# A change to a kernel

A Trainium2 kernel in Tile. Each change is traced through the code before it is run; then its result is given, and at the end why.

## The inputs

From the reference program:

~~~python
D_MODEL = 1024
BATCH = 1
SEQ = 1024
DEPTH = 1
DEC_BATCH = 1
DEC_SEQ = 256
PAST_LEN = 128
N_MIXERS = 2
CONV_WIDTH = 3
MLSTM_HEADS = 8
QK_DIM = D_MODEL // (2 * MLSTM_HEADS)
V_DIM = D_MODEL // MLSTM_HEADS
QK_W = MLSTM_HEADS * QK_DIM
MLSTM_PROJ = 2 * QK_W + 2 * D_MODEL + 4 * MLSTM_HEADS
CHUNK = 128
D_FF = -(-8 * D_MODEL // (3 * 256)) * 256
EPS = 1e-6
kernel_name = "hybrid_conv_mlstm_bidir_encoder"
_drawn_inputs = setup_inputs
def setup_inputs(seed: int = 0) -> dict:
    key = jax.random.key(seed)
    ks = jax.random.split(key, 16)
    n_conv = (DEPTH + N_MIXERS - 1) // N_MIXERS
    n_ml = DEPTH // N_MIXERS
    H = MLSTM_HEADS
    nrm = lambda k, s, scale: jax.random.normal(k, s, jnp.float32) * scale
    gb = jax.random.normal(ks[7], (n_ml, 4 * H), jnp.float32)
    gate_offset = jnp.concatenate([jnp.zeros((H,)), 3.0 * jnp.ones((H,)),
                                   jnp.zeros((H,)), 3.0 * jnp.ones((H,))]).astype(jnp.float32)
    return {
        "x_prompt": nrm(ks[0], (BATCH, SEQ, D_MODEL), 1.0),
        "x_sample": nrm(ks[1], (DEC_BATCH, DEC_SEQ, D_MODEL), 1.0),
        "norms": 1.0 + nrm(ks[2], (DEPTH, 4, D_MODEL), 0.05),
        "conv_w_in": nrm(ks[3], (n_conv, D_MODEL, 3 * D_MODEL), D_MODEL ** -0.5),
        "conv_w": nrm(ks[4], (n_conv, CONV_WIDTH, D_MODEL), CONV_WIDTH ** -0.5),
        "conv_w_out": nrm(ks[5], (n_conv, D_MODEL, D_MODEL), D_MODEL ** -0.5),
        "mlstm_w_in": nrm(ks[6], (n_ml, D_MODEL, MLSTM_PROJ), D_MODEL ** -0.5),
        "mlstm_b_gate": gate_offset + 0.3 * gb,
        "mlstm_norm": 1.0 + nrm(ks[8], (n_ml, D_MODEL), 0.05),
        "mlstm_w_out": nrm(ks[9], (n_ml, D_MODEL, D_MODEL), D_MODEL ** -0.5),
        "ffn_w_in": nrm(ks[10], (DEPTH, D_MODEL, 2 * D_FF), D_MODEL ** -0.5),
        "ffn_w_out": nrm(ks[11], (DEPTH, D_FF, D_MODEL), D_FF ** -0.5),
    }
def setup_inputs(seed=0):
    import zlib
    import numpy as np
    out = dict(_drawn_inputs(seed))
    spreads = {}
    factors = {}
    for name, (base, spread) in spreads.items():
        noise = np.random.default_rng([zlib.crc32(name.encode()), seed]).standard_normal(out[name].shape)
        drawn = base * np.exp(spread * noise) if base else spread * noise
        out[name] = __import__('jax').numpy.asarray(drawn.astype(out[name].dtype))
    for name, factor in factors.items():
        out[name] = (out[name] * factor).astype(out[name].dtype)
    return out
~~~

## The kernel

This version passes the check below.

~~~python
from contextlib import ExitStack
import concourse.bass as bass
import concourse.tile as tile
from concourse import mybir
from concourse._compat import with_exitstack
from concourse.masks import make_identity
F32 = mybir.dt.float32
F32R = mybir.dt.float32r
AF = mybir.ActivationFunctionType
ALU = mybir.AluOpType
P = 128
D = 1024
KD = D // P
H = D // 2
SEQ_P, SEQ_S = 1024, 256
T = SEQ_P + SEQ_S
NT = T // P
F = 2816
KF = F // P
EPS = 1e-6
CH = [(0, 512), (512, 512), (1024, 256)]
GROUPS = [[2 * j, 2 * j + 1] for j in range(9)] + [[18, 19, 20, 21]]
@with_exitstack
def encoder_kernel(ctx: ExitStack, tc: tile.TileContext, xT, x, g0T, gB, cwT, w1, w2, w3, w4, out_p, out_s):
    nc = tc.nc
    PS = bass.MemoryType.PSUM
    const = ctx.enter_context(tc.tile_pool(name="const", bufs=1))
    tmp = ctx.enter_context(tc.tile_pool(name="tmp", bufs=3))
    raws = ctx.enter_context(tc.tile_pool(name="raws", bufs=2))
    ring = ctx.enter_context(tc.tile_pool(name="ring", bufs=3))
    big = ctx.enter_context(tc.tile_pool(name="big", bufs=1))
    ps = ctx.enter_context(tc.tile_pool(name="ps", bufs=8, space=PS))
    dram = ctx.enter_context(tc.tile_pool(name="dram", bufs=1, space=bass.MemoryType.DRAM))
    g0 = const.tile([P, KD], F32, tag="g0", name="g0")
    nc.scalar.dma_start(g0, g0T)
    cw = const.tile([P, 3, KD], F32, tag="cw", name="cw")
    nc.scalar.dma_start(cw, cwT)
    ident = const.tile([P, P], F32, tag="ident", name="ident")
    make_identity(nc, ident)
    nhalf = const.tile([P, 4], F32, tag="nhalf", name="nhalf")
    nc.vector.memset(nhalf, -0.5)
    x1d = dram.tile([NT, P, D], F32, tag="x1d", name="x1d")
    def f32(ap):
        return ap.bitcast(F32)
    def split(hi, lo, src):
        nc.scalar.activation(hi, src, AF.Copy)
        nc.vector.tensor_tensor(out=lo, in0=src, in1=f32(hi), op=ALU.subtract)
    def new_ps(name):
        return ps.tile([P, 512], F32, tag="mm", name=name)
    order = []
    for d in range(KD):
        order += [("w1", s * KD + d) for s in (1, 2, 0)]
    order += [("w2", k) for k in range(KD)]
    for f in range(KF):
        order += [("w3", f), ("w3", KF + f)]
        for grp in GROUPS:
            if f == min(grp[-1] + 1, KF - 1):
                order += [("w4", k) for k in grp]
    pos = {key: i for i, key in enumerate(order)}
    srcs = {"w1": w1, "w2": w2, "w3": w3, "w4": w4}
    raw_tiles, w_tiles, home = {}, {}, {}
    state = {"raw": 0, "split": 0}
    def load_raw(i, pieces=1):
        kind, a = order[i]
        r = raws.tile([P, D], F32, tag="raw", name=f"raw{i}")
        raw_tiles[i] = r
        n = D // pieces
        for p in range(pieces):
            nc.sync.dma_start(r[:, p * n : (p + 1) * n], srcs[kind][a][:, p * n : (p + 1) * n])
            yield
    def ensure(i, pieces=1):
        i = min(i, len(order) - 1)
        while state["raw"] <= min(i + 1, len(order) - 1):
            for _ in load_raw(state["raw"]):
                pass
            state["raw"] += 1
        while state["split"] <= i:
            s = state["split"]
            if order[s] in home:
                hi, lo = home[order[s]](s)
            else:
                hi = ring.tile([P, D], F32R, tag="wh", name=f"wh{s}")
                lo = ring.tile([P, D], F32R, tag="wl", name=f"wl{s}")
            r = raw_tiles.pop(s)
            n = D // pieces
            for p in range(pieces):
                sl = slice(p * n, (p + 1) * n)
                split(hi[:, sl], lo[:, sl], r[:, sl])
            w_tiles[s] = (hi, lo)
            state["split"] += 1
    def mm_feat(outs, wt, xs):
        hi, lo = wt
        for k in range(KD):
            sl = slice(k * P, (k + 1) * P)
            for j, (w, part) in enumerate(((hi, 0), (hi, 1), (lo, 0))):
                for o, c, n in outs:
                    nc.tensor.matmul(
                        o[:, :n], w[:, sl], xs(c, k, part),
                        start=k == 0 and j == 0, stop=k == KD - 1 and j == 2,
                    )
    def mm_tok(outs, xs, wts):
        for k, (hi, lo) in enumerate(wts):
            for j, (part, w) in enumerate(((0, hi), (0, lo), (1, hi))):
                for h, o in enumerate(outs):
                    nc.tensor.matmul(
                        o, xs(k, part), w[:, h * H : (h + 1) * H],
                        start=k == 0 and j == 0, stop=k == len(wts) - 1 and j == 2,
                    )
    def rstd(dst, sums, n):
        nc.vector.tensor_scalar(out=dst, in0=sums, scalar1=1.0 / D, scalar2=EPS, op0=ALU.mult, op1=ALU.add)
        nc.gpsimd.tensor_tensor(out=dst, in0=dst, in1=nhalf[:, :n], op=ALU.pow)
    def small(n, name):
        return tmp.tile([P, 4], F32, tag="small", name=name, bufs=8)[:, :n]
    def bigtile(c, part, dt, name):
        return big.tile([P, KD, CH[c][1]], dt, tag=f"b{part}{c}", name=name)
    z = {}
    with tc.tile_pool(name="ph1", bufs=1) as ph:
        ones = ph.tile([P, P], F32, tag="ones", name="ones")
        nc.vector.memset(ones, 1.0)
        UW = T + 4
        u = ph.tile([P, UW], F32, tag="u", name="u")
        for col in (0, SEQ_P + 1, SEQ_P + 2, UW - 1):
            nc.vector.memset(u[:, col : col + 1], 0.0)
        r1 = ph.tile([P, T], F32, tag="r1", name="r1")
        r2 = ph.tile([P, T], F32, tag="r2", name="r2")
        def u_off(t):
            return 1 + t if t < SEQ_P else 3 + t
        xts, h1 = [], []
        def load_x(c, k0, k1):
            t0, n = CH[c]
            if k0 == 0:
                xts.append(bigtile(c, "h", F32, f"xt{c}"))
            nc.sync.dma_start(xts[c][:, k0:k1], xT[k0:k1, :, t0 : t0 + n].rearrange("k p t -> p k t"))
        first = load_raw(0, 2)
        next(first)
        load_x(0, 0, 1)
        load_x(0, 1, 2)
        next(first, None)
        load_x(0, 2, 4)
        load_x(0, 4, 6)
        load_x(0, 6, 8)
        next(first, None)
        state["raw"] = 1
        def split_x(c):
            n = CH[c][1]
            hh = ph.tile([P, KD, n], F32R, tag=f"hh{c}", name=f"hh{c}")
            hl = ph.tile([P, KD, n], F32R, tag=f"hl{c}", name=f"hl{c}")
            h1.append((hh, hl))
            for k in range(KD):
                s = g0[:, k : k + 1]
                nc.scalar.activation(hh[:, k], xts[c][:, k], AF.Copy, scale=s)
                nc.vector.scalar_tensor_tensor(
                    out=hl[:, k], in0=xts[c][:, k], scalar=s, in1=f32(hh[:, k]),
                    op0=ALU.mult, op1=ALU.subtract,
                )
        sums = {}
        def sumsq_x(c):
            n = CH[c][1]
            sq = bigtile(c, "l", F32, f"sq{c}")
            sums[c] = sq[:, 0]
            for k in range(KD):
                nc.scalar.activation(sq[:, k], xts[c][:, k], AF.Square)
                if k:
                    nc.vector.tensor_tensor(out=sq[:, 0], in0=sq[:, 0], in1=sq[:, k], op=ALU.add)
        dgs = {}
        def stats_a(c):
            q = CH[c][1] // P
            st = new_ps(f"st{c}")
            for i in range(q):
                nc.tensor.matmul(
                    st[:, i : i + 1], sums[c][:, i * P : (i + 1) * P], ones[:, 0:1], start=True, stop=True
                )
            r = small(q, f"rx{c}")
            rstd(r, st[:, :q], q)
            dg = tmp.tile([P, 512], F32, tag="tb", name=f"dg{c}")
            for i in range(q):
                nc.vector.tensor_scalar(
                    out=dg[:, i * P : (i + 1) * P], in0=ident, scalar1=r[:, i : i + 1], scalar2=None,
                    op0=ALU.mult,
                )
            dgs[c] = dg
        def stats_b(c):
            t0, n = CH[c]
            bc = new_ps(f"bc{c}")
            nc.tensor.matmul(bc[:, :n], ones, dgs[c][:, :n], start=True, stop=True)
            a = r1[:, t0 : t0 + n]
            nc.scalar.activation(a, bc[:, :n], AF.Copy)
            nc.scalar.activation(r2[:, t0 : t0 + n], bc[:, :n], AF.Square)
        hx = lambda c, k, part: h1[c][part][:, k, :]
        pt, tb, cs = {}, {}, {}
        def mm1(d, s, chunks):
            outs = []
            for c in chunks:
                pt[s, c] = new_ps(f"p{s}{d}_{c}")
                outs.append((pt[s, c], c, CH[c][1]))
            mm_feat(outs, w_tiles[pos["w1", s * KD + d]], hx)
        def evac_c(d, c):
            t0, n = CH[c]
            cs[c] = tmp.tile([P, 512], F32, tag="ta", name=f"cs{d}_{c}")
            nc.vector.tensor_tensor(
                out=cs[c][:, :n], in0=pt[1, c][:, :n], in1=r2[:, t0 : t0 + n], op=ALU.mult
            )
        def evac_v(d, c):
            t0, n = CH[c]
            uo = u_off(t0)
            nc.vector.tensor_tensor(
                out=u[:, uo : uo + n], in0=cs[c][:, :n], in1=pt[2, c][:, :n], op=ALU.mult
            )
        def conv(d, c):
            t0, n = CH[c]
            uo = u_off(t0) - 1
            tb[c] = tmp.tile([P, 512], F32, tag="tb", name=f"tb{d}_{c}")
            t = tb[c][:, :n]
            nc.scalar.activation(t, u[:, uo : uo + n], AF.Copy, scale=cw[:, 0, d : d + 1])
            for j in (1, 2):
                nc.vector.scalar_tensor_tensor(
                    out=t, in0=u[:, uo + j : uo + j + n], scalar=cw[:, j, d : d + 1], in1=t,
                    op0=ALU.mult, op1=ALU.add,
                )
            nc.vector.tensor_tensor(out=t, in0=t, in1=r1[:, t0 : t0 + n], op=ALU.mult)
        def evac_b(d, c):
            n = CH[c][1]
            if c not in z:
                z[c] = tuple(bigtile(c, part, F32R, f"z{part}{c}") for part in "hl")
            zt = tmp.tile([P, 512], F32, tag="ta", name=f"zt{d}_{c}")
            nc.vector.tensor_tensor(out=zt[:, :n], in0=tb[c][:, :n], in1=pt[0, c][:, :n], op=ALU.mult)
            split(z[c][0][:, d], z[c][1][:, d], zt[:, :n])
        ensure(0, 2)
        split_x(0)
        ensure(1)
        load_x(1, 0, 4)
        load_x(1, 4, 8)
        mm1(0, 1, [0])
        sumsq_x(0)
        ensure(2)
        mm1(0, 2, [0])
        load_x(2, 0, 8)
        split_x(1)
        stats_a(0)
        mm1(0, 0, [0])
        stats_b(0)
        sumsq_x(1)
        evac_c(0, 0)
        evac_v(0, 0)
        mm1(0, 1, [1])
        split_x(2)
        stats_a(1)
        mm1(0, 2, [1])
        stats_b(1)
        sumsq_x(2)
        evac_c(0, 1)
        evac_v(0, 1)
        mm1(0, 0, [1])
        stats_a(2)
        mm1(0, 1, [2])
        stats_b(2)
        ensure(3)
        evac_c(0, 2)
        mm1(0, 2, [2])
        evac_v(0, 2)
        mm1(0, 0, [2])
        ensure(4)
        for c in range(3):
            conv(0, c)
            evac_b(0, c)
        for d in range(1, KD):
            for s in (1, 2, 0):
                ensure(pos["w1", s * KD + d] + 2)
                mm1(d, s, range(3))
                for c in range(3):
                    {1: evac_c, 2: evac_v, 0: evac_b}[s](d, c)
                if s == 2:
                    for c in range(3):
                        conv(d, c)
    h2 = {}
    with tc.tile_pool(name="ph2", bufs=1) as ph:
        for k in range(3, KD):
            home["w2", k] = lambda s: (
                ph.tile([P, D], F32R, tag=f"w2h{s}", name=f"w2h{s}"),
                ph.tile([P, D], F32R, tag=f"w2l{s}", name=f"w2l{s}"),
            )
        gb = []
        for i in (0, 1):
            gb.append(ph.tile([P, D], F32, tag=f"gb{i}", name=f"gb{i}"))
            nc.sync.dma_start(gb[i], gB[i].partition_broadcast(P))
        hts = {}
        def sumsq(parts, name):
            acc = small(2, name)
            for h, src in enumerate(parts):
                junk = tmp.tile([P, 512], F32, tag="ta", name=f"j_{name}_{h}")
                nc.scalar.activation(junk, src, AF.Square, accum_out=acc[:, h : h + 1])
            tot = small(1, name + "t")
            nc.vector.tensor_tensor(out=tot, in0=acc[:, 0:1], in1=acc[:, 1:2], op=ALU.add)
            rstd(tot, tot, 1)
            return tot
        def halves(ap):
            return [ap[:, :H], ap[:, H:]]
        def transposes(i):
            c = min(i // 4, 2)
            if c not in h2:
                h2[c] = tuple(bigtile(c, part, F32R, f"h2{part}{c}") for part in "hl")
            t0 = i * P - CH[c][0]
            for q in range(2):
                o = new_ps(f"tr{i}_{q}")
                for k in range(4):
                    nc.tensor.transpose(
                        o[:, k * P : (k + 1) * P], hts[i][:, (4 * q + k) * P : (4 * q + k + 1) * P], ident
                    )
                ov = o.rearrange("p (k t) -> p k t", k=4)
                split(
                    h2[c][0][:, 4 * q : 4 * q + 4, t0 : t0 + P],
                    h2[c][1][:, 4 * q : 4 * q + 4, t0 : t0 + P],
                    ov,
                )
        w2t = []
        for i in range(NT):
            c = min(i // 4, 2)
            t0 = i * P - CH[c][0]
            if i == 0:
                ensure(pos["w2", KD - 1])
                w2t = [w_tiles[pos["w2", k]] for k in range(KD)]
            xt = ph.tile([P, D], F32, tag="xt", name=f"x{i}", bufs=2)
            nc.sync.dma_start(xt, x[i])
            o = [new_ps(f"mx{i}_{h}") for h in range(2)]
            mm_tok(o, lambda k, part: z[c][part][:, k, t0 : t0 + P], w2t)
            r = sumsq(o, f"n1_{i}")
            x1 = ph.tile([P, D], F32, tag="x1", name=f"x1_{i}", bufs=2)
            for h in range(2):
                sl = slice(h * H, (h + 1) * H)
                nc.vector.scalar_tensor_tensor(
                    out=x1[:, sl], in0=o[h], scalar=r, in1=gb[0][:, sl], op0=ALU.mult, op1=ALU.mult
                )
            nc.vector.tensor_tensor(out=x1, in0=x1, in1=xt, op=ALU.add)
            nc.sync.dma_start(x1d[i], x1)
            r = sumsq(halves(x1), f"n2_{i}")
            hts[i] = ph.tile([P, D], F32, tag="ht", name=f"ht{i}", bufs=2)
            nc.vector.scalar_tensor_tensor(
                out=hts[i], in0=x1, scalar=r, in1=gb[1], op0=ALU.mult, op1=ALU.mult
            )
            if i:
                transposes(i - 1)
            if i == NT - 1:
                ensure(pos["w3", KF] + 1)
        xs2 = lambda c, k, part: h2[c][part][:, k, :]
        ig, iu = pos["w3", 0], pos["w3", KF]
        outs0 = {(s, c): new_ps(f"f0{s}_{c}") for s in (0, 1) for c in (0, 1)}
        mm_feat([(outs0[0, c], c, 512) for c in (0, 1)], w_tiles[ig], xs2)
        transposes(NT - 1)
        mm_feat([(outs0[1, c], c, 512) for c in (0, 1)], w_tiles[iu], xs2)
        for s in (0, 1):
            outs0[s, 2] = new_ps(f"f0{s}_2")
            mm_feat([(outs0[s, 2], 2, 256)], w_tiles[(ig, iu)[s]], xs2)
    with tc.tile_pool(name="ph3", bufs=1) as ph:
        yacc = [ph.tile([P, D], F32, tag=f"y{i}", name=f"y{i}") for i in range(NT)]
        acts = {}
        for k in range(KF - 2):
            home["w4", k] = lambda s: (
                ph.tile([P, D], F32R, tag="w4h", name=f"w4h{s}", bufs=2),
                ph.tile([P, D], F32R, tag="w4l", name=f"w4l{s}", bufs=2),
            )
        def act_evac(f, outs):
            ah = ph.tile([P, T], F32R, tag="ah", name=f"ah{f}", bufs=4)
            al = ph.tile([P, T], F32R, tag="al", name=f"al{f}", bufs=4)
            acts[f] = (ah, al)
            for c, (t0, n) in enumerate(CH):
                sl = tmp.tile([P, 512], F32, tag="ta", name=f"sl{f}_{c}")
                nc.scalar.activation(sl[:, :n], outs[0, c][:, :n], AF.Silu)
                a = tmp.tile([P, 512], F32, tag="tb", name=f"a{f}_{c}")
                nc.vector.tensor_tensor(out=a[:, :n], in0=sl[:, :n], in1=outs[1, c][:, :n], op=ALU.mult)
                split(ah[:, t0 : t0 + n], al[:, t0 : t0 + n], a[:, :n])
        def ffn_in(f):
            outs = {}
            for s in (0, 1):
                i = pos["w3", s * KF + f]
                ensure(i + 2)
                for c in range(3):
                    outs[s, c] = new_ps(f"f{f}{s}_{c}")
                mm_feat([(outs[s, c], c, CH[c][1]) for c in range(3)], w_tiles[i], xs2)
            act_evac(f, outs)
        def ffn_out(grp):
            last = grp[-1] == KF - 1
            ensure(pos["w4", grp[-1]] + 2)
            wts = [w_tiles[pos["w4", k]] for k in grp]
            if last:
                g3 = raws.tile([P, D], F32, tag="raw", name="g3")
                nc.sync.dma_start(g3, gB[2].partition_broadcast(P))
            for i in range(NT):
                o = [new_ps(f"o{grp[0]}_{i}_{h}") for h in range(2)]
                mm_tok(o, lambda k, part: acts[grp[k]][part][:, i * P : (i + 1) * P], wts)
                y = yacc[i]
                for h in range(2):
                    sl = slice(h * H, (h + 1) * H)
                    if grp[0] == 0:
                        nc.scalar.activation(y[:, sl], o[h], AF.Copy)
                    else:
                        nc.vector.tensor_tensor(out=y[:, sl], in0=y[:, sl], in1=o[h], op=ALU.add)
                if last:
                    r = sumsq(halves(y), f"n3_{i}")
                    xr = raws.tile([P, D], F32, tag="raw", name=f"xr{i}")
                    nc.sync.dma_start(xr, x1d[i])
                    dst = out_p[i] if i < SEQ_P // P else out_s[i - SEQ_P // P]
                    for h in range(2):
                        sl = slice(h * H, (h + 1) * H)
                        nc.vector.scalar_tensor_tensor(
                            out=y[:, sl], in0=y[:, sl], scalar=r, in1=g3[:, sl], op0=ALU.mult, op1=ALU.mult
                        )
                        nc.vector.tensor_tensor(out=y[:, sl], in0=y[:, sl], in1=xr[:, sl], op=ALU.add)
                        nc.sync.dma_start(dst[:, sl], y[:, sl])
        act_evac(0, outs0)
        for f in range(1, KF):
            ffn_in(f)
            for grp in GROUPS:
                if f == min(grp[-1] + 1, KF - 1):
                    ffn_out(grp)
def kernel(
    x_prompt, x_sample, norms, conv_w_in, conv_w, conv_w_out,
    mlstm_w_in, mlstm_b_gate, mlstm_norm, mlstm_w_out, ffn_w_in, ffn_w_out,
):
    import numpy as np
    import concourse.bacc as bacc
    from concourse.bass_utils import run_bass_kernel_spmd
    a = np.ascontiguousarray
    def tiled(w, nm):
        return a(np.asarray(w).reshape(KD, P, nm, P).transpose(2, 1, 0, 3).reshape(nm, P, D))
    x = np.concatenate([np.asarray(x_prompt)[0], np.asarray(x_sample)[0]], axis=0)
    nr = np.asarray(norms)[0]
    ins = {
        "xT": a(x.T.reshape(KD, P, T)),
        "x": a(x.reshape(NT, P, D)),
        "g0T": a(nr[0].reshape(KD, P).T),
        "gB": a(nr[1:4]),
        "cwT": a(np.asarray(conv_w)[0].reshape(3, KD, P).transpose(2, 0, 1)),
        "w1": tiled(conv_w_in[0], 3 * KD),
        "w2": a(np.asarray(conv_w_out)[0].reshape(KD, P, D)),
        "w3": tiled(ffn_w_in[0], 2 * KF),
        "w4": a(np.asarray(ffn_w_out)[0].reshape(KF, P, D)),
    }
    outs = {"out_p": (SEQ_P // P, P, D), "out_s": (SEQ_S // P, P, D)}
    nc = bacc.Bacc("TRN2", target_bir_lowering=False, num_devices=1, dynamic_dma_scratch_size=1024)
    args = [nc.dram_tensor(k, v.shape, F32, kind="ExternalInput").ap() for k, v in ins.items()]
    args += [nc.dram_tensor(k, s, F32, kind="ExternalOutput").ap() for k, s in outs.items()]
    with tile.TileContext(nc) as tc:
        encoder_kernel(tc, *args)
    r = run_bass_kernel_spmd(nc, [ins], core_ids=[0])
    got = r.results[0]
    return (
        got["out_p"].reshape(1, SEQ_P, D),
        got["out_s"].reshape(1, SEQ_S, D),
    )
~~~

## The check

Each version is built for the chip and then run in the instruction-level simulator with its race detector on. The run must end, and the outputs must be finite and agree with the reference within bounds. A version can fail by a data race, a semaphore race, a deadlock, NaN or inf, wrong values, a read of memory that it has not written, or a refusal by the build. The simulator fills memory that was never written with NaN and refuses most reads of bytes that still belong to an earlier tile. Tile gives a tile its slot at its first write; tiles of one tag take their slots in the order in which the code first writes them, while other ready work may be reordered; a deadlock over slots is found when the kernel is built. The race detector takes semaphore waits and drains, with what follows from them, as order. Queue order serves between TensorE's matmuls and transposes, except in the row-tile case below; on another engine it does not order a compute instruction's write after an earlier compute instruction's read, whatever the distance. It also counts as data races, when nothing orders them, two engines on one PSUM bank and 32-partition quadrant, reads included; two matmuls from different row tiles of one tiling mode into one bank and quadrant; and two Pool instructions in which different Q7 cores both read or both write the same 16 partitions, the cores being counted from each operand's start partition. A wait on an engine's compute instruction covers its earlier compute instructions. Most reads of SBUF or PSUM bytes last written under another tensor's name are refused, padding included.

## Change 1, to the kernel above

~~~diff
--- before.py
+++ after.py
@@ -31,14 +31,15 @@
     big = ctx.enter_context(tc.tile_pool(name="big", bufs=1))
     ps = ctx.enter_context(tc.tile_pool(name="ps", bufs=8, space=PS))
     dram = ctx.enter_context(tc.tile_pool(name="dram", bufs=1, space=bass.MemoryType.DRAM))
+    nhalf = const.tile([P, 4], F32, tag="nhalf", name="nhalf")
+    nc.vector.memset(nhalf, -0.5)
     g0 = const.tile([P, KD], F32, tag="g0", name="g0")
     nc.scalar.dma_start(g0, g0T)
+    warm = const.tile([P, 4], F32, tag="warm", name="warm")
+    nc.scalar.activation(warm, nhalf, AF.Copy)
     cw = const.tile([P, 3, KD], F32, tag="cw", name="cw")
-    nc.scalar.dma_start(cw, cwT)
     ident = const.tile([P, P], F32, tag="ident", name="ident")
     make_identity(nc, ident)
-    nhalf = const.tile([P, 4], F32, tag="nhalf", name="nhalf")
-    nc.vector.memset(nhalf, -0.5)
     x1d = dram.tile([NT, P, D], F32, tag="x1d", name="x1d")
     def f32(ap):
         return ap.bitcast(F32)
@@ -60,19 +61,14 @@
     srcs = {"w1": w1, "w2": w2, "w3": w3, "w4": w4}
     raw_tiles, w_tiles, home = {}, {}, {}
     state = {"raw": 0, "split": 0}
-    def load_raw(i, pieces=1):
+    def load_raw(i):
         kind, a = order[i]
-        r = raws.tile([P, D], F32, tag="raw", name=f"raw{i}")
-        raw_tiles[i] = r
-        n = D // pieces
-        for p in range(pieces):
-            nc.sync.dma_start(r[:, p * n : (p + 1) * n], srcs[kind][a][:, p * n : (p + 1) * n])
-            yield
-    def ensure(i, pieces=1):
+        raw_tiles[i] = raws.tile([P, D], F32, tag="raw", name=f"raw{i}")
+        nc.sync.dma_start(raw_tiles[i], srcs[kind][a])
+    def ensure(i):
         i = min(i, len(order) - 1)
         while state["raw"] <= min(i + 1, len(order) - 1):
-            for _ in load_raw(state["raw"]):
-                pass
+            load_raw(state["raw"])
             state["raw"] += 1
         while state["split"] <= i:
             s = state["split"]
@@ -81,11 +77,7 @@
             else:
                 hi = ring.tile([P, D], F32R, tag="wh", name=f"wh{s}")
                 lo = ring.tile([P, D], F32R, tag="wl", name=f"wl{s}")
-            r = raw_tiles.pop(s)
-            n = D // pieces
-            for p in range(pieces):
-                sl = slice(p * n, (p + 1) * n)
-                split(hi[:, sl], lo[:, sl], r[:, sl])
+            split(hi, lo, raw_tiles.pop(s))
             w_tiles[s] = (hi, lo)
             state["split"] += 1
     def mm_feat(outs, wt, xs):
@@ -106,6 +98,7 @@
                         o, xs(k, part), w[:, h * H : (h + 1) * H],
                         start=k == 0 and j == 0, stop=k == len(wts) - 1 and j == 2,
                     )
+            yield k
     def rstd(dst, sums, n):
         nc.vector.tensor_scalar(out=dst, in0=sums, scalar1=1.0 / D, scalar2=EPS, op0=ALU.mult, op1=ALU.add)
         nc.gpsimd.tensor_tensor(out=dst, in0=dst, in1=nhalf[:, :n], op=ALU.pow)
@@ -131,22 +124,25 @@
             if k0 == 0:
                 xts.append(bigtile(c, "h", F32, f"xt{c}"))
             nc.sync.dma_start(xts[c][:, k0:k1], xT[k0:k1, :, t0 : t0 + n].rearrange("k p t -> p k t"))
-        first = load_raw(0, 2)
-        next(first)
-        load_x(0, 0, 1)
-        load_x(0, 1, 2)
-        next(first, None)
-        load_x(0, 2, 4)
-        load_x(0, 4, 6)
-        load_x(0, 6, 8)
-        next(first, None)
-        state["raw"] = 1
-        def split_x(c):
+        stage = bigtile(1, "l", F32, "stage")
+        wd = w1.rearrange("(s d) p (k c) -> d k p s c", s=3, k=KD)
+        for k in range(KD):
+            load_x(0, k, k + 1)
+            nc.sync.dma_start(stage[:, k, : 3 * P].rearrange("p (s c) -> p s c", s=3), wd[0, k])
+        nc.sync.dma_start(cw, cwT)
+        for i in range(3):
+            w_tiles[i] = tuple(
+                ring.tile([P, D], F32R, tag=f"w{part}", name=f"w{part}{i}") for part in "hl"
+            )
+        state["raw"] = state["split"] = 3
+        def split_x(c, ks=range(KD)):
             n = CH[c][1]
-            hh = ph.tile([P, KD, n], F32R, tag=f"hh{c}", name=f"hh{c}")
-            hl = ph.tile([P, KD, n], F32R, tag=f"hl{c}", name=f"hl{c}")
-            h1.append((hh, hl))
-            for k in range(KD):
+            if ks[0] == 0:
+                h1.append(
+                    tuple(ph.tile([P, KD, n], F32R, tag=f"h{part}{c}", name=f"h{part}{c}") for part in "hl")
+                )
+            hh, hl = h1[c]
+            for k in ks:
                 s = g0[:, k : k + 1]
                 nc.scalar.activation(hh[:, k], xts[c][:, k], AF.Copy, scale=s)
                 nc.vector.scalar_tensor_tensor(
@@ -225,42 +221,54 @@
             zt = tmp.tile([P, 512], F32, tag="ta", name=f"zt{d}_{c}")
             nc.vector.tensor_tensor(out=zt[:, :n], in0=tb[c][:, :n], in1=pt[0, c][:, :n], op=ALU.mult)
             split(z[c][0][:, d], z[c][1][:, d], zt[:, :n])
-        ensure(0, 2)
-        split_x(0)
-        ensure(1)
+        for s in (1, 2, 0):
+            pt[s, 0] = new_ps(f"p{s}0_0")
+        for k in range(KD):
+            split_x(0, [k])
+            for i in range(3):
+                hi, lo = w_tiles[i]
+                sl = slice(k * P, (k + 1) * P)
+                src = (1, 2, 0)[i] * P
+                split(hi[:, sl], lo[:, sl], stage[:, k, src : src + P])
+            for i, s in enumerate((1, 2, 0)):
+                hi, lo = w_tiles[i]
+                sl = slice(k * P, (k + 1) * P)
+                for j, (w, part) in enumerate(((hi, 0), (hi, 1), (lo, 0))):
+                    nc.tensor.matmul(
+                        pt[s, 0], w[:, sl], hx(0, k, part),
+                        start=k == 0 and j == 0, stop=k == KD - 1 and j == 2,
+                    )
         load_x(1, 0, 4)
         load_x(1, 4, 8)
-        mm1(0, 1, [0])
-        sumsq_x(0)
-        ensure(2)
-        mm1(0, 2, [0])
         load_x(2, 0, 8)
         split_x(1)
+        sumsq_x(0)
+        mm1(0, 1, [1])
         stats_a(0)
-        mm1(0, 0, [0])
+        split_x(2)
+        mm1(0, 2, [1])
         stats_b(0)
-        sumsq_x(1)
         evac_c(0, 0)
         evac_v(0, 0)
-        mm1(0, 1, [1])
-        split_x(2)
+        sumsq_x(1)
+        mm1(0, 0, [1])
         stats_a(1)
-        mm1(0, 2, [1])
+        mm1(0, 1, [2])
         stats_b(1)
-        sumsq_x(2)
         evac_c(0, 1)
         evac_v(0, 1)
-        mm1(0, 0, [1])
+        sumsq_x(2)
+        conv(0, 0)
+        evac_b(0, 0)
+        mm1(0, 2, [2])
+        ensure(3)
         stats_a(2)
-        mm1(0, 1, [2])
+        mm1(0, 0, [2])
         stats_b(2)
-        ensure(3)
         evac_c(0, 2)
-        mm1(0, 2, [2])
         evac_v(0, 2)
-        mm1(0, 0, [2])
         ensure(4)
-        for c in range(3):
+        for c in (1, 2):
             conv(0, c)
             evac_b(0, c)
         for d in range(1, KD):
@@ -312,17 +320,27 @@
                     h2[c][1][:, 4 * q : 4 * q + 4, t0 : t0 + P],
                     ov,
                 )
-        w2t = []
+        ensure(pos["w2", KD - 1])
+        w2t = [w_tiles[pos["w2", k]] for k in range(KD)]
+        mx = {}
+        def mm2(*tiles):
+            runs = []
+            for i in tiles:
+                mx[i] = [new_ps(f"mx{i}_{h}") for h in range(2)]
+                c = min(i // 4, 2)
+                t0 = i * P - CH[c][0]
+                xs = lambda k, part, c=c, t0=t0: z[c][part][:, k, t0 : t0 + P]
+                runs.append(mm_tok(mx[i], xs, w2t))
+            for _ in zip(*runs):
+                pass
         for i in range(NT):
-            c = min(i // 4, 2)
-            t0 = i * P - CH[c][0]
-            if i == 0:
-                ensure(pos["w2", KD - 1])
-                w2t = [w_tiles[pos["w2", k]] for k in range(KD)]
             xt = ph.tile([P, D], F32, tag="xt", name=f"x{i}", bufs=2)
             nc.sync.dma_start(xt, x[i])
-            o = [new_ps(f"mx{i}_{h}") for h in range(2)]
-            mm_tok(o, lambda k, part: z[c][part][:, k, t0 : t0 + P], w2t)
+            if i == 0:
+                mm2(0, 1)
+            elif i > 1:
+                mm2(i)
+            o = mx.pop(i)
             r = sumsq(o, f"n1_{i}")
             x1 = ph.tile([P, D], F32, tag="x1", name=f"x1_{i}", bufs=2)
             for h in range(2):
@@ -333,18 +351,19 @@
             nc.vector.tensor_tensor(out=x1, in0=x1, in1=xt, op=ALU.add)
             nc.sync.dma_start(x1d[i], x1)
             r = sumsq(halves(x1), f"n2_{i}")
-            hts[i] = ph.tile([P, D], F32, tag="ht", name=f"ht{i}", bufs=2)
+            hts[i] = ph.tile([P, D], F32, tag="ht", name=f"ht{i}", bufs=3)
             nc.vector.scalar_tensor_tensor(
                 out=hts[i], in0=x1, scalar=r, in1=gb[1], op0=ALU.mult, op1=ALU.mult
             )
-            if i:
-                transposes(i - 1)
+            if i > 1:
+                transposes(i - 2)
             if i == NT - 1:
                 ensure(pos["w3", KF] + 1)
         xs2 = lambda c, k, part: h2[c][part][:, k, :]
         ig, iu = pos["w3", 0], pos["w3", KF]
         outs0 = {(s, c): new_ps(f"f0{s}_{c}") for s in (0, 1) for c in (0, 1)}
         mm_feat([(outs0[0, c], c, 512) for c in (0, 1)], w_tiles[ig], xs2)
+        transposes(NT - 2)
         transposes(NT - 1)
         mm_feat([(outs0[1, c], c, 512) for c in (0, 1)], w_tiles[iu], xs2)
         for s in (0, 1):
@@ -385,9 +404,17 @@
                 g3 = raws.tile([P, D], F32, tag="raw", name="g3")
                 nc.sync.dma_start(g3, gB[2].partition_broadcast(P))
             for i in range(NT):
+                y = yacc[i]
+                end = last and i == NT - 1
+                xs = lambda k, part: acts[grp[k]][part][:, i * P : (i + 1) * P]
                 o = [new_ps(f"o{grp[0]}_{i}_{h}") for h in range(2)]
-                mm_tok(o, lambda k, part: acts[grp[k]][part][:, i * P : (i + 1) * P], wts)
-                y = yacc[i]
+                if end:
+                    for h in range(2):
+                        for _ in mm_tok([o[h]], xs, [[w[:, h * H : (h + 1) * H] for w in hl] for hl in wts]):
+                            pass
+                else:
+                    for _ in mm_tok(o, xs, wts):
+                        pass
                 for h in range(2):
                     sl = slice(h * H, (h + 1) * H)
                     if grp[0] == 0:
@@ -395,17 +422,23 @@
                     else:
                         nc.vector.tensor_tensor(out=y[:, sl], in0=y[:, sl], in1=o[h], op=ALU.add)
                 if last:
-                    r = sumsq(halves(y), f"n3_{i}")
-                    xr = raws.tile([P, D], F32, tag="raw", name=f"xr{i}")
-                    nc.sync.dma_start(xr, x1d[i])
-                    dst = out_p[i] if i < SEQ_P // P else out_s[i - SEQ_P // P]
-                    for h in range(2):
-                        sl = slice(h * H, (h + 1) * H)
-                        nc.vector.scalar_tensor_tensor(
-                            out=y[:, sl], in0=y[:, sl], scalar=r, in1=g3[:, sl], op0=ALU.mult, op1=ALU.mult
-                        )
-                        nc.vector.tensor_tensor(out=y[:, sl], in0=y[:, sl], in1=xr[:, sl], op=ALU.add)
-                        nc.sync.dma_start(dst[:, sl], y[:, sl])
+                    if i:
+                        finish(i - 1, g3)
+                    if end:
+                        finish(i, g3)
+        def finish(i, g3):
+            y = yacc[i]
+            r = sumsq(halves(y), f"n3_{i}")
+            xr = raws.tile([P, D], F32, tag="raw", name=f"xr{i}")
+            nc.sync.dma_start(xr, x1d[i])
+            dst = out_p[i] if i < SEQ_P // P else out_s[i - SEQ_P // P]
+            for h in range(2):
+                sl = slice(h * H, (h + 1) * H)
+                nc.vector.scalar_tensor_tensor(
+                    out=y[:, sl], in0=y[:, sl], scalar=r, in1=g3[:, sl], op0=ALU.mult, op1=ALU.mult
+                )
+                nc.vector.tensor_tensor(out=y[:, sl], in0=y[:, sl], in1=xr[:, sl], op=ALU.add)
+                nc.sync.dma_start(dst[:, sl], y[:, sl])
         act_evac(0, outs0)
         for f in range(1, KF):
             ffn_in(f)
~~~

### Trace

1. Hunks in order.
   - Constants: `nhalf` moves up, new tag `warm` in `const`, and `cw`'s DMA leaves the scalar queue.
   - `load_raw`/`ensure` lose their pieces; `split` now takes whole tiles.
   - `mm_tok` becomes a generator that yields `k`.
   - Phase 1 load: `stage` (tag `bl1`), view `wd`, `cw` on sync, three preallocated ring pairs, state set to 3, `split_x` by `ks`.
   - Phase 1 start: a k-outer loop for chunk 0, then a reordered schedule.
   - Phase 2: `mm2` interleaves tiles 0 and 1, `ht` gets 3 buffers, transposes lag by two.
   - Phase 3: the last tile is done half by half; `finish` lags by one tile.

2. Constants. `nc.scalar.activation(warm, nhalf, AF.Copy)` reads `nhalf` after `nc.vector.memset(nhalf, -0.5)`, all four columns written, under the same name. `warm` has no reader. `cw` is written by `nc.sync.dma_start(cw, cwT)`, before the first `conv`. Each const tag is unique, so no slot is shared. Closed.

3. Weight view. `w1` is [24, 128, 1024] with row `s*KD+d`. `"(s d) p (k c) -> d k p s c"` with s=3 gives d=8, c=128; `wd[0, k]` is [128, 3, 128]. Block s of `stage[:, k]` holds columns k*128..k*128+127 of row s*8, which is w1 tile (s, d=0). `src = (1, 2, 0)[i] * P` picks s=1,2,0 for i=0,1,2, and `order[0..2]` is s=1,2,0. So `w_tiles[0]` is s=1, as `pos["w1", 8]`=0 requires. Only `stage[:, k, :384]` is written; reads end at 256+128=384. No unwritten byte is read.

4. Is the generator exhausted everywhere? `load_raw` is now plain and called plainly. `mm_tok` is called in `mm2`, drained by `zip(*runs)`, and in `ffn_out`, drained by both loops. With two runs of 8 yields, zip takes k=7 from run 0, then k=7 from run 1; the next call ends run 0. Matmuls precede each yield, so run 1 has issued its `stop=True` ones. With a single run likewise. In `mm2` the lambda binds `c` and `t0` as defaults, so the runs do not share them. Closed.

5. k loop. `split_x(0, [0])` appends `h1[0]`; k=1..7 have `ks[0] != 0` and reuse it. Later `split_x(1)` and `split_x(2)` append indices 1 and 2. At k=0, j=0 each of three banks gets `start`; at k=7, j=2 each gets `stop`. The three groups are in three different PSUM tiles, hence three banks; the Trainium skill's PSUM page says a first matmul clears written-bits for its own bank only, so interleaving is harmless. Terms are hi·hi, hi·lo, lo·hi as in `mm_feat`.

6. PSUM slots, 8 in tag `mm`, first writes: p1_0, p2_0, p0_0, p1_1, st0, p2_1, bc0, p0_1 fill eight. The ninth, st1, comes after `rstd` on st0, copies of bc0, `evac_c(0, 0)` and `evac_v(0, 0)` in code, so four slots can free without anything later. Then p1_2 and bc1 make seven live; `evac_c(0, 1)`, `evac_v(0, 1)`, `evac_b(0, 0)` free p1_1, p2_1, p0_0 ahead of p2_2, st2, p0_2, bc2. No wait on later work.

7. SBUF tags in phase 1. `bl1`: stage, sq1, then z l1; all stage reads are in the k loop before `sumsq_x(1)`. `bh0`/`bl0`: xt0 is last read by `sumsq_x(0)` and sq0 by `stats_a(0)`, both before `evac_b(0, 0)` creates z[0]. `tb` (3): dg0, dg1, tb0, then dg2 takes dg0's slot, read by `stats_b(0)` earlier. `ta` (3): cs0, cs1, zt0, then cs2 after `evac_v(0, 0)`. Ring (3): wh3 in `ensure(3)` needs w0 (s=1), last read by `mm1(0, 1, [2])`, which is earlier; wh4 needs s=2, last read by `mm1(0, 2, [2])`, earlier; wh5 comes after `mm1(0, 0, [2])`. Closed.

8. Does the early `conv(0, 0)` read u before it is written? It reads columns 0..513. Column 513 is token 512, in chunk 1, written by `evac_v(0, 1)`, which precedes it. Column 0 is zeroed. `r1[0:512]` comes from `stats_b(0)`. `conv(0, 1)` reads 512..1025, with 1025 zeroed; `conv(0, 2)` reads 1026..1283, both ends zeroed. For d=1, `evac_v` follows all three d=0 convs. Closed.

9. `split(hi, lo, raw_tiles.pop(s))` calls `.bitcast` on a tile rather than a slice. Tiles are used as access patterns elsewhere: `o.rearrange` on a PSUM tile, `nc.vector.memset(nhalf, ...)`. The class is not printed; nothing printed shows a refusal, so a small doubt stays.

10. Phase 2 slots. `transposes(0)` at i=2 writes h2[0] into `bh0`, still held by z[0] until `mm2(3)`. Could that close a cycle? First writes: mx0, mx1, mx2, tr0 fill eight banks; mx3 needs mx0 and tr1 needs mx1, both released by their x1 work, independent of h2. So mx3 runs, z[0] frees, the splits go, tr0 frees. While the splits wait, i=2's statistics are other ready work. For z[1]: h2[1] starts with `transposes(4)` at i=6 and needs mx7. At i=7, mx7 can use banks of mx5 or earlier transposes; tr4 is only two banks. No cycle.

11. `ht`: ht_i needs ht_{i-3}, whose `transposes(i-3)` is issued at iteration i-1 and reads into PSUM. At the end, `mm_feat` for chunks 0,1 needs tiles 0..7; `transposes(7)` is at i=9. Tiles 8,9 (chunk 2) are transposed before chunk 2's `mm_feat`. Banks there: f00_0, f00_1, tr8, tr9 (6), then f01_0, f01_1 (8); f00_2 waits for tr splits, which depend only on z[2], already read by mx9.

12. Space. Common bytes: const 32+96+512+32+32=704; tmp 6144+6144+256=12544; raws 8192; ring 24576; big 81920; sum 127936. Phase 1 adds 512+5152+5120+5120+81920=97824, total 225760. Phase 2 adds 40960+8192+8192+8192+12288=77824, total 205760. Phase 3 adds 40960+16384+40960=98304, total 226240. The Trainium skill's SBUF page gives 224 KiB active, 229376 bytes; less a 1024-byte scratch that is 228352. Only 32 bytes of growth matter; the third `ht` buffer fits in phase 2's slack.

13. Phase 3. For `end`, the weight halves are sliced to 512 columns and `outs=[o[h]]` makes `h*H`=0 inside, so the right half is used. `finish` is defined before `act_evac(0, outs0)` and the calls. `finish(i - 1, g3)` follows y's add; `raw` has two slots, g3 and one xr at a time, each xr released by its adds. i=9 runs finish(8) then finish(9), so every tile is stored once. Closed.

14. No fault was met. The riskiest new access is the early `conv(0, 0)` reading column 513 of u; `evac_v(0, 1)` above it closes it. The remaining doubt is the build's view of whole-tile `bitcast` and the new rearranged DMA. The forecast is a pass.

Verdict before the run: it passes the check (chance of passing: 88 in 100).

### Result

The version passed the check.

## Why change 1 passed

A near version read memory that it had not written, or went out of bounds:

~~~text
RuntimeError: Attempt to read data for sbuf tensor u_93 (id: 12) accessed memory that's partially uninitialized
~~~

From that version to this one:

~~~diff
--- before.py
+++ after.py
@@ -253,6 +253,4 @@
         sumsq_x(1)
         mm1(0, 0, [1])
-        conv(0, 0)
-        evac_b(0, 0)
         stats_a(1)
         mm1(0, 1, [2])
@@ -261,4 +259,6 @@
         evac_v(0, 1)
         sumsq_x(2)
+        conv(0, 0)
+        evac_b(0, 0)
         mm1(0, 2, [2])
         ensure(3)
~~~

The change moves `conv(0, 0)` from behind all three chunks to between chunk 1 and chunk 2, and there it could most easily have broken. For chunk 0, `uo = u_off(t0) - 1` is 0 and n is 512. The j=2 tap therefore reads columns 2 to 513 of `u`. `evac_v(0, 0)` writes only 1 to 512, and the memsets cover 0, 1025, 1026 and 1283. Column 513 is token 512, the first of chunk 1, and `evac_v(0, 1)` writes it as part of 513 to 1024. That call now stands before `conv(0, 0)`.

The near version calls `conv(0, 0)` before `stats_a(1)`, hence before `evac_v(0, 1)`. Its message reports a partially uninitialized read of `u_93`. It prints no column; 513 in the j=2 tap is the likely one, since the j=0 and j=1 taps read 0 to 511 and 1 to 512, all written.

The rule is the check's own: no read of bytes never written. The column numbers come from the code. The kernel before the change was protected by running every `conv` after all three `evac_v` calls.

On a chip. No chip run of this version is shown, and a pass in the simulator leaves that open.

The trace in hindsight. Step 8 decided it: it asked whether `conv(0, 0)` reads `u` too early, found column 513 and named `evac_v(0, 1)` as its writer. The near version's message agrees. The pass settles the doubt that step 9 left open, whether a whole tile accepts `bitcast`, which rested on a class that is not printed. It also settles step 14's doubt about the rearranged weight DMA in the build, and agrees with the slot orders of steps 6, 10 and 11 and the space sums of step 12.

To carry over. When a chunk's convolution is moved ahead of other chunks, compute the last column that its furthest tap reads, and check that the neighbouring chunk's write of that halo column comes earlier in the code.
